# A change to a kernel

A Trainium2 kernel in Tile. Each change is traced through the code before it is run; then its result is given, and at the end why.

## The inputs

From the reference program:

~~~python
D_MODEL = 1024
BATCH = 1
SEQ = 1024
DEPTH = 1
PLE_DIM = 256
RMS_EPS = 1e-6
RWKV_HEADS = 8
RWKV_HEAD_DIM = 64
RWKV_WIDTH = RWKV_HEADS * RWKV_HEAD_DIM
DECAY_LORA = 64
AAA_LORA = 64
GATE_LORA = 128
GN_EPS = 64e-5
RWKV_COLS = 3 * RWKV_WIDTH + DECAY_LORA + AAA_LORA + GATE_LORA
DIFF_HEADS = 4
DIFF_HEAD_DIM = 64
DIFF_QK_WIDTH = DIFF_HEADS * 2 * DIFF_HEAD_DIM
DIFF_V_DIM = 2 * DIFF_HEAD_DIM
DIFF_V_WIDTH = DIFF_HEADS * DIFF_V_DIM
DIFF_COLS = 2 * DIFF_QK_WIDTH + DIFF_V_WIDTH
ROPE_THETA = 10000.0
Q_BLOCK = 128
GATE_COLS = 2 * D_MODEL
IN_COLS = RWKV_COLS + DIFF_COLS + GATE_COLS
N_GROUPS = 4
EXPERTS_PER_GROUP = 8
N_EXPERTS = N_GROUPS * EXPERTS_PER_GROUP
TOP_K = 2
EXPERT_FF = 512
ROW_BLOCK = 128
kernel_name = 'hybrid_rwkv7_diffattn_hmoe_block'
~~~

The reference program's inputs, by name, type and shape:

~~~text
x: float32 [1, 1024, 1024]
p: float32 [1, 1, 1024, 256]
norm_mix: float32 [1, 1024]
w_in: float32 [1, 1024, 5376]
rwkv_mu: float32 [1, 1792]
rwkv_w0: float32 [1, 512]
rwkv_w2: float32 [1, 64, 512]
rwkv_a0: float32 [1, 512]
rwkv_a2: float32 [1, 64, 512]
rwkv_g2: float32 [1, 128, 512]
rwkv_k_k: float32 [1, 512]
rwkv_k_a: float32 [1, 512]
rwkv_r_k: float32 [1, 8, 64]
rwkv_ln_w: float32 [1, 512]
rwkv_ln_b: float32 [1, 512]
q_norm: float32 [1, 64]
k_norm: float32 [1, 64]
lambda_q1: float32 [1, 64]
lambda_k1: float32 [1, 64]
lambda_q2: float32 [1, 64]
lambda_k2: float32 [1, 64]
subln_w: float32 [1, 128]
w_branch_rwkv: float32 [1, 512, 1024]
w_branch_diff: float32 [1, 512, 1024]
w_out: float32 [1, 1024, 1024]
norm_ffn: float32 [1, 1024]
w_group: float32 [1, 1024, 4]
b_group: float32 [1, 4]
w_expert_router: float32 [1, 1024, 32]
b_expert_router: float32 [1, 32]
w_gate: float32 [1, 32, 1024, 512]
w_up: float32 [1, 32, 1024, 512]
w_down: float32 [1, 32, 512, 1024]
norm_ple: float32 [1, 1024]
w_ple_gate: float32 [1, 1024, 1024]
w_ple_proj: float32 [1, 256, 1024]
~~~

## The kernel

This version passes the check below. Parts that the changes do not touch are left out, as marked.

~~~python
import math
from contextlib import ExitStack
from itertools import chain
import concourse.bass as bass
import concourse.tile as tile
from concourse import mybir
import concourse._compat as _compat
def _warn_once_fixed(msg, *args, **kwargs):
    pass
_compat.warn_once_per_call_stack = _warn_once_fixed
_compat.log.warn_once_per_call_stack = _warn_once_fixed
try:
    bass.log.warn_once_per_call_stack = _warn_once_fixed
except Exception:
    pass
F32 = mybir.dt.float32
F32R = mybir.dt.float32r
I32 = mybir.dt.int32
AF = mybir.ActivationFunctionType
OP = mybir.AluOpType
AX = mybir.AxisListType
PSUM = bass.MemoryType.PSUM
DRAM = bass.MemoryType.DRAM
S = 1024
D = 1024
NT = S // 128
KT = D // 128
W = 512
RC = 1792
DC = 1536
NH = 8
EPS = 1e-6
GN_EPS = 64e-5
NEG = -3.0e38
C0 = math.exp(-0.5)
LAM_INIT = 0.8 - 0.6
NE = 32
FF = 512
def bcast_rows(ap, n, parts=128, off=0):
    return bass.AP(tensor=ap.tensor, offset=ap.offset + off, ap=[[0, parts], [1, n]])
class Kern:
    def __init__(self, ctx, tc, A, out, dbg=None):
        self.ctx, self.tc, self.nc, self.A, self.out = ctx, tc, tc.nc, A, out
        self.dbg = dbg or {}
        self.ovat, self.npre = 17, 5
        self.flush = (self.ovat, NE - 1)
        self.pre, self.bigat = (0, 1, 1, 1, 1, 1, 2, 2), 1
        self.nearly, self.nhold = 0, 4
        self.w2seq = "sog sol sog l ogy l l l l"
        self.hv = 1
        self.atn, self.w1gap, self.w1n, self.fln = 2.6, 3, 1.5, 0.6
    def pool(self, name, bufs=1, space=None, ctx=None, side="left"):
        kw = {"reuse_waits": "tile", "side": side} if space is None else {"space": space}
        return (ctx or self.ctx).enter_context(self.tc.tile_pool(name=name, bufs=bufs, **kw))
    def mm3(self, ps, lh, ll, rh, rl, start, stop):
        mm = self.nc.tensor.matmul
        mm(ps, lh, rh, start=start, stop=False)
        mm(ps, lh, rl, start=False, stop=False)
        mm(ps, ll, rh, start=False, stop=stop)
    def split(self, hi, lo, src, scale=None, after=None):
        nc = self.nc
        if scale is None:
            a = nc.scalar.activation(hi, src, AF.Copy)
            b = nc.vector.tensor_tensor(lo, src, hi.bitcast(F32), op=OP.subtract)
            if after is not None:
                self.issue_after(a, after[0])
                self.issue_after(b, after[1])
        else:
            nc.scalar.activation(hi, src, AF.Copy, scale=scale)
            nc.vector.scalar_tensor_tensor(lo, src, scale, hi.bitcast(F32), op0=OP.mult, op1=OP.subtract)
    def rsqrt(self, pool, x, n, tag):
        nc = self.nc
        y = pool.tile([128, n], F32, name=tag + "y", tag=tag + "y")
        t = pool.tile([128, n], F32, name=tag + "t", tag=tag + "t")
        yi, xi = y.bitcast(I32), x.bitcast(I32)
        nc.vector.tensor_scalar(yi, xi, 1, None, op0=OP.arith_shift_right)
        nc.vector.tensor_scalar(yi, yi, -1.0, float(0x5F3759DF), op0=OP.mult, op1=OP.add)
        for _ in range(3):
            nc.vector.tensor_mul(t, y, y)
            nc.vector.scalar_tensor_tensor(t, t, -0.5, x, op0=OP.mult, op1=OP.mult)
            nc.vector.scalar_tensor_tensor(y, t, 1.5, y, op0=OP.add, op1=OP.mult)
        return y
    def consts(self):
        nc, A = self.nc, self.A
        cp = self.pool("consts")
        self.cp = cp
        jp = cp.tile([128, 128], F32, name="jp")
# ... lines 88 to 90 left out
        ident = cp.tile([128, 128], F32, name="ident")
        nc.vector.tensor_scalar(ident, jp, 0.0, None, op0=OP.is_equal)
        self.ident = ident
        self.mask = cp.tile([128, 512], F32, name="gmask")
        for b in range(4):
            nc.vector.tensor_scalar(self.mask[:, b * 128:(b + 1) * 128], jp, 0.0, None,
                                    op0=OP.is_ge if b % 2 else OP.is_gt)
    def wkv_consts(self, cp):
        nc, A = self.nc, self.A
        jp = self.jp
        pidx = cp.tile([128, 1], F32, name="pidx")
        nc.gpsimd.iota(pidx, pattern=[[0, 1]], base=0, channel_multiplier=1,
                       allow_small_or_imprecise_dtypes=True)
        self.ht = cp.tile([128, 2], F32, name="ht")
        nc.vector.tensor_scalar(self.ht[:, 0:1], pidx, 64.0, -C0, op0=OP.is_ge, op1=OP.mult)
        nc.vector.tensor_scalar(self.ht[:, 1:2], pidx, 64.0, -C0, op0=OP.is_lt, op1=OP.mult)
        self.tmat = cp.tile([128, 128], F32, name="tmat")
        nc.vector.tensor_scalar(self.tmat, self.mask[:, 128:256], -C0, None, op0=OP.mult)
        nc.vector.tensor_scalar(self.tmat, self.tmat, self.ht[:, 1:2], None, op0=OP.subtract)
        self.mu = cp.tile([128, RC], F32, name="mu")
        nc.sync.dma_start(self.mu, bcast_rows(A["rwkv_mu"], RC))
        self.wa0 = cp.tile([128, 2 * W], F32, name="wa0")
# ... lines 113 to 115 left out
        self.wa2 = cp.tile([128, W], F32, name="wa2")
        nc.sync.dma_start(self.wa2[:64], A["rwkv_w2"][0])
        nc.sync.dma_start(self.wa2[64:], A["rwkv_a2"][0])
        self.g2 = cp.tile([128, W], F32, name="g2")
        nc.sync.dma_start(self.g2, A["rwkv_g2"][0])
    def wkv_rows(self, cp, names):
        for nm in names:
            t = cp.tile([128, W], F32, name=nm)
            self.nc.sync.dma_start(t, bcast_rows(self.A["rwkv_" + nm], W))
            setattr(self, nm, t)
    def stage_a(self, q, mid):
        nc, A = self.nc, self.A
        nm = q.tile([128, D], F32, name="nmix")
        xs = []
        ss = q.tile([128, NT], F32, name="xss")
        sq = q.tile([128, D], F32, name="xsq")
        for t in range(NT):
            x = q.tile([128, D], F32, name=f"xt{t}")
# ... lines 134 to 148 left out
    def transpose_split(self, src, hi, lo, n, off):
        nc = self.nc
        for b in range(0, n, 4):
            ps = self.ps.tile([128, 4, 128], F32, name="tp", tag="sb"[b // 4], bufs=3)
            for i in range(4):
                nc.tensor.transpose(ps[:, i, :], src[:, (b + i) * 128:(b + i + 1) * 128], self.ident)
            self.split(hi[:, b:b + 4, off:off + 128], lo[:, b:b + 4, off:off + 128], ps)
    def load_w(self, src, c0, n):
        nc = self.nc
        hi = self.wp.tile([128, KT, 256], F32R, name="whi", bufs=2)
        lo = self.wp.tile([128, KT, 256], F32R, name="wlo", bufs=2)
        for b in range(2):
            raw = self.wp.tile([128, KT // 2, 256], F32, name="wraw", bufs=1)
            ks = slice(4 * b, 4 * b + 4)
            nc.sync.dma_start(raw, src[b * 512:(b + 1) * 512, c0:c0 + n].rearrange("(k p) n -> p k n", p=128))
            self.split(hi[:, ks], lo[:, ks], raw)
        return hi, lo
    def inproj_tok(self, w, dst, row0, dcol):
        nc = self.nc
        hi, lo = w
        for t2 in range(NT // 2):
            ps = self.ps.tile([128, 2, 256], F32, name="pj", tag="a", bufs=2)
# ... lines 171 to 177 left out
            ev = self.wp.tile([128, 2, 256], F32, name="pjev", bufs=2)
# ... lines 179 to 182 left out
    def rwkv_setup(self):
        nc = self.nc
        q = self.wk
        self.ln_w = q.tile([128, W], F32, name="ln_w")
        nc.sync.dma_start(self.ln_w, bcast_rows(self.A["rwkv_ln_w"], W))
        self.Sb = []
        for i in range(2):
            s = q.tile([128, 4, 128], F32, name=f"S{i}", tag=f"S{i}", bufs=1)
# ... lines 191 to 193 left out
        for i in range(2):
            if i == 0:
                a = q.tile([128, NH, 128], F32, name=f"Xd{i}", tag=f"Xd{i}", bufs=1)
                nc.gpsimd.memset(a, 0.0)
                self.Xd.append(a)
            b = q.tile([128, NH, 128], F32, name=f"XT{i}", tag=f"XT{i}", bufs=1)
            nc.gpsimd.memset(b, 0.0)
            self.XdT.append(b)
    def rwkv_prep(self, c):
        nc, q = self.nc, self.wq
        T = lambda n, shape, bufs=1: q.tile(shape, F32, name=n, tag=n, bufs=bufs)
        R = lambda n: q.tile([128, W], F32, name=n, tag="row", bufs=self.rowb)
        P = T(f"P{c % 2}", [128, RC], 1)
        nc.sync.dma_start(P, self.prd[c * 128 + 1:c * 128 + 129, :])
        Q = T("Q", [128, RC], 1)
# ... lines 209 to 219 left out
        pl = self.ps.tile([128, 512], F32, name="pl", tag="b", bufs=3)
# ... lines 221 to 226 left out
        for i in range(2):
            pu = self.ps.tile([128, W], F32, name="pu", tag="s", bufs=3)
# ... lines 229 to 231 left out
        nc.scalar.activation(ua, ua, AF.Tanh, scale=0.5)
        nc.vector.tensor_scalar(ua, ua, 0.5, 0.5, op0=OP.mult, op1=OP.add)
        sg, a = ua[:, 0, :], ua[:, 1, :]
        pg = self.ps.tile([128, W], F32, name="pg", tag="s", bufs=3)
# ... lines 236 to 239 left out
        pc = self.ps.tile([128, W], F32, name="pc", tag="s", bufs=3)
# ... lines 241 to 245 left out
        nc.scalar.activation(iv, pc, AF.Exp, scale=-1.0)
        nc.vector.scalar_tensor_tensor(ee, sg, C0, pc, op0=OP.mult, op1=OP.add)
        nc.scalar.activation(ee, ee, AF.Exp)
        pt = self.ps.tile([128, 4, 2], F32, name="pt", tag="s", bufs=3)
# ... lines 250 to 267 left out
        be = R("be")
        ka = R("ka")
        nc.gpsimd.tensor_tensor(be, kk, a, op=OP.mult)
# ... lines 271 to 285 left out
        AR = T("AR", [128, 4, 2, 128])
        BK = T("BK", [128, 4, 2, 128])
        n = 0
        for dst, srcs in ((AR, (al, rh)), (BK, (be, ka))):
            for half in range(2):
                ps = self.ps.tile([128, 2, 2, 128], F32, name="ptr", tag="b", bufs=3)
# ... lines 292 to 301 left out
        LT = T("LT", [128, NH, 128])
        for hb in range(2):
            ps = self.ps.tile([128, 4, 128], F32, name="pLT", tag="b", bufs=3)
# ... lines 305 to 317 left out
    def rwkv_gram(self, c, R):
        nc, q = self.nc, self.wk
        T = lambda n, shape, bufs=1: q.tile(shape, F32, name=n, tag=n, bufs=bufs)
        AR = T("AR", [128, 4, 2, 128], 2)
        BK = T("BK", [128, 4, 2, 128], 1)
# ... lines 323 to 328 left out
        XT = T("LT", [128, NH, 128], 1)
        nc.sync.dma_start(XT, self.sp["LT"][c])
        G = T("G", [128, NH, 3, 128], self.gb)
# ... lines 332 to 334 left out
        for h in range(NH):
# ... lines 336 to 338 left out
            ps = self.ps.tile([128, 3, 128], F32, name="pG", tag="s", bufs=3)
# ... lines 340 to 344 left out
    def rwkv_inv(self, c4, q, tag, bufs):
        nc = self.nc
        T = lambda n, shape, bufs=1: q.tile(shape, F32, name=n, tag=n, bufs=bufs)
        cs = slice(4 * c4, 4 * c4 + 4)
        big = lambda: T(tag, [128, 2, W], bufs).rearrange("p a n -> p (a n)").rearrange("p (i j) -> p i j", i=32)
        L = big()
        nc.sync.dma_start(L, self.ld[cs].rearrange("c h b s t -> (c h b) s t"))
        X = big()
# ... lines 353 to 366 left out
    def rwkv_levels(self, c, R):
        nc, q = self.nc, self.wk
        T = lambda n, shape, bufs=1: q.tile(shape, F32, name=n, tag=n, bufs=bufs)
        LT = R["LT"]
# ... lines 371 to 376 left out
        mm = nc.tensor.matmul
        Q = T("Q32", [128, NH, 32])
        ps = self.ps.tile([128, NH, 32], F32, name="pQ", tag="s", bufs=3)
# ... lines 380 to 386 left out
        ps = self.ps.tile([128, 2, NH, 32], F32, name="pQ2", tag="s", bufs=3)
# ... lines 388 to 397 left out
        Q = T("Q64", [128, NH, 64])
        ps = self.ps.tile([128, NH, 64], F32, name="pQ3", tag="s", bufs=3)
# ... lines 400 to 404 left out
        ps = self.ps.tile([128, NH, 64], F32, name="pQ4", tag="s", bufs=3)
# ... lines 406 to 410 left out
    def rwkv_step(self, c, R):
        nc, q = self.nc, self.wk
        T = lambda n, shape, bufs=1: q.tile(shape, F32, name=n, tag=n, bufs=bufs)
        G, AR, v, be, ka = R["G"], R["AR"], R["v"], R["be"], R["ka"]
        XT = self.XdT[c % 2]
        So, Sn = self.Sb[c % 2], self.Sb[(c + 1) % 2]
        mm = nc.tensor.matmul
# ... lines 418 to 420 left out
        ps = self.ps.tile([128, W], F32, name="pR", tag="b", bufs=3)
# ... lines 422 to 431 left out
        ps = self.ps.tile([128, W], F32, name="pS", tag="b", bufs=3)
# ... lines 433 to 439 left out
        if c < NT - 1:
# ... lines 441 to 443 left out
            ps = self.ps.tile([128, 4, 128], F32, name="pD", tag="b", bufs=3)
# ... lines 445 to 457 left out
    def rwkv_out(self, c, R):
        nc, q = self.nc, self.wk
        T = lambda n, shape, bufs=1: q.tile(shape, F32, name=n, tag=n, bufs=bufs)
        G, AR, v, sa = R["G"], R["AR"], R["v"], R["sa"]
        So = self.Sb[c % 2]
        mm = nc.tensor.matmul
        py = self.ps.tile([128, W], F32, name="pY", tag="b", bufs=3)
# ... lines 465 to 474 left out
        nc.vector.tensor_reduce(mn, h3(py), axis=AX.X, op=OP.add)
# ... lines 476 to 491 left out
        ps = self.ps.tile([128, 4, 128], F32, name="tpo", tag="b", bufs=3)
# ... lines 493 to 499 left out
    def attn_consts(self, cp):
        nc, A = self.nc, self.A
        self.cneg = cp.tile([128, 512], F32, name="cneg")
        nc.gpsimd.memset(self.cneg, 0.0)
        nc.vector.tensor_scalar(self.cneg[:, 384:512], self.jp, 0.0, NEG, op0=OP.is_gt, op1=OP.mult)
        cs = cp.tile([128, NT, 128], F32, name="cs", tag="at1", bufs=1)
        nc.sync.dma_start(cs, A["rope"].rearrange("(t p) n -> p t n", p=128))
        gq = cp.tile([128, 2, 64], F32, name="gq")
# ... lines 508 to 510 left out
        self.cg = cp.tile([128, NT, 2, 64], F32, name="cg")
        self.sgn = cp.tile([128, NT, 2, 64], F32, name="sgn")
# ... lines 513 to 519 left out
        lv = cp.tile([128, 4, 64], F32, name="lv")
        for i, nm in enumerate(("lambda_q1", "lambda_k1", "lambda_q2", "lambda_k2")):
            nc.sync.dma_start(lv[:, i], bcast_rows(A[nm], 64))
        lp = cp.tile([128, 2, 64], F32, name="lp")
        nc.vector.tensor_mul(lp[:, 0], lv[:, 0], lv[:, 1])
        nc.vector.tensor_mul(lp[:, 1], lv[:, 2], lv[:, 3])
        le = cp.tile([128, 2], F32, name="le")
        nc.vector.tensor_reduce(le, lp, axis=AX.X, op=OP.add)
        nc.scalar.activation(le, le, AF.Exp)
        self.nlam = cp.tile([128, 1], F32, name="nlam")
        nc.vector.tensor_sub(self.nlam, le[:, 1:2], le[:, 0:1])
        nc.vector.tensor_scalar(self.nlam, self.nlam, -LAM_INIT, None, op0=OP.add)
        self.sub = cp.tile([128, 128], F32, name="subw")
        nc.sync.dma_start(self.sub, bcast_rows(A["subln_w"], 128))
        nc.vector.tensor_scalar(self.sub, self.sub, 1.0 - LAM_INIT, None, op0=OP.mult)
    def attn_pre(self, h, b, qk):
        nc, q = self.nc, self.at
        T = lambda n, shape, bufs=1: q.tile(shape, F32, name=n, tag=n, bufs=bufs)
# ... lines 538 to 565 left out
    def attn_stack(self, qk, st):
        nc, q = self.nc, self.at
        T = lambda n, shape, bufs=1, dt=F32: q.tile(shape, dt, name=n, tag=n, bufs=bufs)
        Q = [T(f"Qs{c}", [128, S], 1, F32R) for c in range(2)]
        KH = [T(f"Kh{c}", [128, S], 1, F32R) for c in range(2)]
        KL = [T(f"Kl{c}", [128, S], 1, F32R) for c in range(2)]
        st.update(Q=Q, KH=KH, KL=KL)
        for b in range(2):
            bs = slice(b * 512, (b + 1) * 512)
            for c in range(2):
                for i in range(2):
                    ps = self.ps.tile([128, 4, 128], F32, name="tpa", tag="b", bufs=3)
# ... lines 578 to 590 left out
    def attention(self):
        nc, q = self.nc, self.at
        T = lambda n, shape, bufs=1, dt=F32: q.tile(shape, dt, name=n, tag=n, bufs=bufs)
        def load(h):
            qk = T("qk", [128, NT, 2, 128])
            return qk, chain(self.attn_pre(h, 0, qk), self.attn_pre(h, 1, qk))
        qk, pre = load(0)
# ... lines 598 to 629 left out
    def attn_scores(self, t, Q, KH, KL):
        nc, q = self.nc, self.at
        T = lambda n, shape, bufs=1: q.tile(shape, F32, name=n, tag=n, bufs=bufs)
# ... lines 633 to 635 left out
        for c in range(2):
            pss = []
            mx = T("mx", [128, 4], 6)
            for b in range(nb):
                w = min(512, n - b * 512)
                ps = self.ps.tile([128, 512], F32, name="sc", tag="s", bufs=3)
                qs, ks = slice(t * 128, (t + 1) * 128), slice(b * 512, b * 512 + w)
                nc.tensor.matmul(ps[:, :w], Q[c][:, qs], KH[c][:, ks], start=True, stop=False)
                nc.tensor.matmul(ps[:, :w], Q[c][:, qs], KL[c][:, ks], start=False, stop=True)
                if b < nb - 1:
                    nc.vector.tensor_reduce(mx[:, 0:1], ps[:, :w], axis=AX.X, op=OP.max)
                else:
                    nc.vector.tensor_tensor_reduce(ps[:, :w], ps[:, :w], self.cneg[:, 512 - w:], 1.0,
                                                   mx[:, 0:1] if b else NEG, OP.add, OP.max, mx[:, 1:2])
                pss.append((ps, w))
            nc.vector.tensor_scalar(mx[:, 1:2], mx[:, 1:2], -1.0, None, op0=OP.mult)
# ... lines 652 to 666 left out
    def attn_values(self, t, late, v, oh, os):
        nc, q = self.nc, self.at
        T = lambda n, shape, bufs=1: q.tile(shape, F32, name=n, tag=n, bufs=bufs)
# ... lines 670 to 672 left out
        for b in range(nb):
            m = min(4, t + 1 - 4 * b)
            ps = self.ps.tile([128, 4, 128], F32, name="tpb", tag="b", bufs=3)
# ... lines 676 to 679 left out
        po = self.ps.tile([128, 128], F32, name="po", tag="b", bufs=3)
        for kt in range(t + 1):
            nc.tensor.matmul(po, aT[:, kt, :], v[:, kt, :], start=(kt == 0), stop=(kt == t))
        nc.scalar.activation(oh[:, t, :], po, AF.Copy, scale=rc[:, 0:1])
        sq = T("osq", [128, 128], 2)
        nc.scalar.activation(sq, oh[:, t, :], AF.Square, accum_out=os[:, t:t + 1])
    def gates(self, w, b):
        nc = self.nc
        hi, lo = w
        for j in range(2):
            for half in range(2):
                ps = self.ps.tile([128, 512], F32, name="pg8", tag="a", bufs=2)
# ... lines 692 to 695 left out
                ev = self.wp.tile([128, 512], F32, name="pjev", bufs=2)
                nc.scalar.activation(ev, ps, AF.Tanh, scale=0.5)
                r = b * 256 + j * 128
                nc.scalar.dma_start(self.gd[r:r + 128, half * 512:half * 512 + 512], ev)
                yield
    def branch(self, i, half, oT, md):
        nc, q = self.nc, self.bp
        T = lambda n, shape, bufs=1, dt=F32: q.tile(shape, dt, name=n, tag=n, bufs=bufs)
        w = self.A[("w_branch_rwkv", "w_branch_diff")[i]]
        for j in range(KT):
            raw = T("braw", [128, 4, 128], 2)
            nc.sync.dma_start(raw, w[0, :, j * 128:(j + 1) * 128].rearrange("(k p) n -> p k n", p=128))
            wh = T("bwh", [128, 4, 128], 2, F32R)
            wl = T("bwl", [128, 4, 128], 2, F32R)
            self.split(wh, wl, raw)
            gt = T("bgt", [128, 512], 2)
            r = i * D + j * 128
            nc.sync.dma_start(gt, self.gd[r:r + 128, half * 512:half * 512 + 512])
            ps = self.ps.tile([128, 512], F32, name="pbr", tag="a", bufs=2)
            for k in range(4):
                self.mm3(ps, wh[:, k, :], wl[:, k, :], oT[0][:, k, :], oT[1][:, k, :], start=(k == 0), stop=(k == 3))
            if i:
                nc.vector.scalar_tensor_tensor(md[j // 4][:, j % 4, :], gt, 1.0, ps, op0=OP.add, op1=OP.mult)
            else:
                m = T("btm", [128, 512], 2)
                nc.vector.scalar_tensor_tensor(m, gt, 1.0, ps, op0=OP.add, op1=OP.mult)
# ... lines 722 to 724 left out
    def branch_diff(self, half, pool, md):
        nc = self.nc
        oT = [pool.tile([128, 4, 512], F32R, name=f"od{z}", tag=f"od{z}", bufs=1) for z in "hl"]
        for t in range(4):
            o = self.bp.tile([128, W], F32, name="orow", tag="orow", bufs=2)
            nc.sync.dma_start(o, self.od[half * 512 + t * 128:half * 512 + (t + 1) * 128, :])
            ps = self.ps.tile([128, 4, 128], F32, name="tpd", tag="a", bufs=2)
# ... lines 732 to 736 left out
        yield from self.branch(1, half, oT, md)
    def load_big(self, src, hi, lo):
        for k in range(0, KT, 2):
            raw = self.wdma(src, k, 2, D).rearrange("p (k n) -> p k n", k=2)
            for i in range(2):
                self.split(hi[:, k + i, :], lo[:, k + i, :], raw[:, i, :])
            yield
    def moe_consts(self, cp):
        nc, A = self.nc, self.A
        self.nffn = cp.tile([128, D], F32, name="nffn")
        nc.sync.dma_start(self.nffn, bcast_rows(A["norm_ffn"], D))
        self.wr = cp.tile([128, KT, 36], F32, name="wr")
        nc.sync.dma_start(self.wr[:, :, 0:4], A["w_group"][0].rearrange("(k p) n -> p k n", p=128))
        nc.sync.dma_start(self.wr[:, :, 4:36], A["w_expert_router"][0].rearrange("(k p) n -> p k n", p=128))
        nfc = cp.tile([128, KT], F32, name="nfc")
        nc.sync.dma_start(nfc, A["norm_ffn"][0].rearrange("(k p) -> p k", p=128))
        nc.vector.tensor_tensor(self.wr, self.wr, nfc[:, :, None].to_broadcast([128, KT, 36]), op=OP.mult)
        self.br = cp.tile([128, 36], F32, name="br")
        nc.sync.dma_start(self.br[:, 0:4], bcast_rows(A["b_group"], 4))
        nc.sync.dma_start(self.br[:, 4:36], bcast_rows(A["b_expert_router"], 32))
        self.desc4 = cp.tile([128, 4], F32, name="desc4")
        nc.vector.tensor_scalar(self.desc4, self.io128[:, :4], -1.0, 4.0, op0=OP.mult, op1=OP.add)
        self.desc8 = cp.tile([128, 8], F32, name="desc8")
        nc.vector.tensor_scalar(self.desc8, self.io128[:, :8], -1.0, 8.0, op0=OP.mult, op1=OP.add)
        self.ustr = cp.tile([128, 128], F32, name="ustr")
        nc.vector.tensor_scalar(self.ustr, self.jp, 0.0, None, op0=OP.is_gt)
    def out_proj(self, t, md, mm, w_hi, w_lo):
        nc, q = self.nc, self.rp
        T = lambda n, shape, bufs=1, dt=F32: q.tile(shape, dt, name=n, tag=n, bufs=bufs)
        rows = slice(t * 128, (t + 1) * 128)
        x = T("x2", [128, D], 3)
        nc.sync.dma_start(x, self.A["x"][0, rows, :])
        m_hi = mm.tile([128, KT, 128], F32R, name="mhi", tag="mhi", bufs=2)
        m_lo = mm.tile([128, KT, 128], F32R, name="mlo", tag="mlo", bufs=2)
        o = (t % 4) * 128
        for i in range(2):
            self.split(m_hi[:, 4 * i:4 * i + 4, :], m_lo[:, 4 * i:4 * i + 4, :], md[i][:, :, o:o + 128], scale=0.5)
        o = 0
        for b in range(2):
            ps = self.ps.tile([128, 512], F32, name="pox", tag="a", bufs=2)
# ... lines 777 to 781 left out
        self.x2st = nc.sync.dma_start(self.x2d[rows, :], x)
        if "x2" in self.dbg:
            nc.sync.dma_start(self.dbg["x2"][rows, :], x)
        h2 = mm.tile([128, D], F32, name="h2", tag="h2", bufs=2)
        ss = T("rss", [128, 1], 2)
        nc.scalar.activation(h2, x, AF.Square, accum_out=ss)
        nc.vector.tensor_scalar(ss, ss, 1.0 / D, EPS, op0=OP.mult, op1=OP.add)
        r = self.rsqrt(q, ss, 1, "rr")
        nc.vector.scalar_tensor_tensor(h2, x, r, self.nffn, op0=OP.mult, op1=OP.mult)
        self.h2st = nc.sync.dma_start(self.h2d[rows, :], h2)
        hT = mm.tile([128, KT, 128], F32, name="h2T", tag="h2T", bufs=2)
        for b in range(2):
            ps = self.ps.tile([128, 4, 128], F32, name="tpr", tag="b", bufs=3)
            for i in range(4):
                k = 4 * b + i
                nc.tensor.transpose(ps[:, i, :], x[:, k * 128:(k + 1) * 128], self.ident)
            nc.scalar.activation(hT[:, 4 * b:4 * b + 4, :], ps, AF.Copy)
        pl = self.ps.tile([128, 36], F32, name="plg", tag="b", bufs=3)
        for k in range(KT):
            nc.tensor.matmul(pl, hT[:, k, :], self.wr[:, k, :], start=(k == 0), stop=(k == KT - 1))
        lg = T("lg", [128, 36], 2)
        nc.vector.scalar_tensor_tensor(lg, pl, r, self.br, op0=OP.mult, op1=OP.add)
        yield
        m = T("gm", [128, 8], 2)
        V = nc.vector
# ... lines 807 to 823 left out
        for i in range(2):
            src = es[:, 2 * i]
            V.tensor_reduce(m[:, 6 + i:7 + i], src, axis=AX.X, op=OP.max)
            V.scalar_tensor_tensor(es[:, 4], src, m[:, 6 + i:7 + i], self.desc8, op0=OP.is_equal, op1=OP.mult)
            V.tensor_reduce(m[:, 0:1], es[:, 4], axis=AX.X, op=OP.max)
            V.tensor_scalar(es[:, 5], es[:, 4], m[:, 0:1], None, op0=OP.is_equal)
# ... lines 830 to 842 left out
        pp = self.ps.tile([128, 32], F32, name="ppos", tag="b", bufs=3)
        nc.tensor.matmul(pp, self.ustr, ms, start=True, stop=(t == 0))
        if t:
            nc.tensor.matmul(pp, self.ones, self.mrun, start=False, stop=True)
        tmp = T("ptmp", [128, 2, 32], 2)
        V.tensor_tensor(tmp, oh[:, t], pp[:, None, :].to_broadcast([128, 2, 32]), op=OP.mult)
        V.tensor_reduce(self.pos[:, t], tmp, axis=AX.X, op=OP.add)
        for i in range(2):
            rid = T("rid", [128, 1], 2)
            V.tensor_scalar(rid, self.tokid, 2.0, float(t * 256 + i + 1), op0=OP.mult, op1=OP.add)
            P = T("ponehot", [128, 128], 2)
            R = T("rtab", [128, 32], 2)
# ... lines 855 to 857 left out
        if t == 0:
            V.tensor_copy(self.mrun, ms)
        else:
            V.tensor_add(self.mrun, self.mrun, ms)
    def ids_of(self, ps, ids, nb):
        V = self.nc.vector
        f = self.rt.tile([128, 32], F32, name="tabf", tag="tabf", bufs=2)[:, :nb]
        V.tensor_scalar(f, ps, 0.5, 8192.0, op0=OP.is_le, op1=OP.mult)
        V.scalar_tensor_tensor(f, ps, -1.0, f, op0=OP.add, op1=OP.add)
        V.tensor_copy(ids[:, 0], f)
        return V.tensor_scalar(ids[:, 1], ids[:, 0], 1, None, op0=OP.arith_shift_right)
    def overflow(self, q):
        nc, V = self.nc, self.nc.vector
        T = lambda n, shape, bufs=1, dt=F32: q.tile(shape, dt, name=n, tag=n, bufs=bufs)
# ... lines 872 to 920 left out
        for g in range(2):
            P = T("owr", [128, 8, 128])
            R = T("rtab", [128, 8, 16])
# ... lines 924 to 935 left out
            if g == 0:
                V.tensor_copy(acc, ps)
            else:
                V.tensor_add(acc, acc, ps)
        self.ids_of(acc, self.ido, 16)
    def weights(self, e):
        return [self.A[n][0, e] for n in ("w_gate", "w_up", "w_down")]
    def raw(self, dt=F32):
        n = self.nraw % (self.prb + 4)
        self.nraw += 1
        if n >= self.prb:
            return self.mdtile((n - self.prb) // 2, dt)
        return self.ep.tile([128, 2 * D], dt, name="ewp", tag="ewp", bufs=self.prb)
    def mdtile(self, i, dt=F32):
        return self.mdp.tile([128, 2 * D], dt, name=f"md{i}", tag=f"md{i}", bufs=2)
    def wdma(self, src, k, kn, cn, raw=None, after=None, sync=False):
        if raw is None:
            raw = self.raw()
        ld = self.nc.sync.dma_start(raw.rearrange("p (k n) -> p k n", n=cn), src[k * 128:(k + kn) * 128, :]
                                    .rearrange("(k p) n -> p k n", p=128))
        if after is not None:
            self.issue_after(ld, after, sync)
        return raw
    def issue_after(self, a, b, sync=False):
        C = mybir.DependencyClass
        self.tc.add_manual_dep(a.ins, b.ins.name, mybir.DependencyInfo(C.Sync if sync else C.NoSync,
                                                                      mybir.DependencyReason.DATA), reason="order")
    def wload(self, src, k, kn, cn, raw=None, pre="e", scale=None, pool=False):
        if raw is None:
            own = None if pre == "e" else self.xp.tile([128, kn * cn], F32, name="owr", tag="owr", bufs=1)
            raw = self.wdma(src, k, kn, cn, own)
        q, n = (self.wsp, self.hib) if pre == "e" else (self.xp, 1)
        w = [q.tile([128, kn * cn], F32R, name=pre + "w" + z, tag=pre + "w" + z, bufs=n) for z in "hl"]
        if scale is None:
            if pool:
                self.nc.gpsimd.tensor_copy(w[0], raw)
                self.nc.gpsimd.tensor_tensor(w[1], raw, w[0].bitcast(F32), op=OP.subtract)
            else:
                self.split(*w, raw, after=(self.lastexp, self.lastid) if pre == "e" else None)
        else:
            for i in range(kn):
                cs = slice(i * cn, (i + 1) * cn)
                self.split(w[0][:, cs], w[1][:, cs], raw[:, cs], scale=scale[:, i:i + 1])
        return [a.rearrange("p (k n) -> p k n", n=cn) for a in w]
    def moe_psum(self):
        t = lambda n, tag, b: self.ps.tile([128, 512], F32, name=n, tag=tag, bufs=b)
        self.pgu = [[t("pg0", "a", 2), t("pu0", "a", 2)], [t("pg1", "s", 3), t("pu1", "s", 3)]]
        self.pey = [t("pey0", "b", 3), t("pey1", "b", 3)]
        self.ptp = [t("ptp0", "s", 3), t("ptp1", "b", 3)]
        self.ntp = 0
    def tp4(self, src, b, n=4):
        ps = self.ptp[self.ntp % 2].rearrange("p (a n) -> p a n", a=4)[:, :n, :]
        self.ntp += 1
        for i in range(n):
            k = n * b + i
            self.nc.tensor.transpose(ps[:, i, :], src[:, k * 128:(k + 1) * 128], self.ident)
        return ps
    def et(self, n, shape, dt=F32):
        return self.xp.tile(shape, dt, name="e" + n, tag="e" + n, bufs=2)
    def expert_x(self, tid):
        xg = self.xg[self.nblk % 2]
        self.nblk += 1
        self.lastx = self.nc.gpsimd.indirect_dma_start(out=xg, out_offset=None, in_=self.h2d,
                                          in_offset=bass.IndirectOffsetOnAxis(ap=tid, axis=0),
                                          bounds_check=S - 1, oob_is_err=False)
        xh = self.et("xh", [128, KT, 128], F32R)
        xl = self.et("xl", [128, KT, 128], F32R)
        for b in range(2):
            self.split(xh[:, 4 * b:4 * b + 4, :], xl[:, 4 * b:4 * b + 4, :], self.tp4(xg, b))
        return xh, xl
    def expert_up(self, x, P, ws, k0):
        for w, ps in zip(ws, P):
            hi, lo = w
            for i in range(hi.shape[1]):
                k = k0 + i
                self.mm3(ps, x[0][:, k, :], x[1][:, k, :], hi[:, i, :], lo[:, i, :],
                         start=(k == 0), stop=(k == KT - 1))
    def expert_act(self, P):
        ac = self.et("ac", [128, FF])
        self.nc.scalar.activation(ac, P[0], AF.Silu)
        self.nc.vector.tensor_mul(ac, ac, P[1])
        return ac
    def expert_down(self, ac, rid, ws):
# ... lines 1019 to 1023 left out
        for hi, lo in ws:
            kn = hi.shape[1]
            for b in range(2):
                cs = slice(b * 512, (b + 1) * 512)
                for i in range(kn):
                    self.mm3(self.pey[b], ah[:, k + i, :], al[:, k + i, :], hi[:, i, cs], lo[:, i, cs],
                             start=(k + i == 0), stop=(k + i == 3))
            k += kn
        for b in range(2):
            self.nc.scalar.activation(y[:, b * 512:(b + 1) * 512], self.pey[b], AF.Copy)
        return self.nc.gpsimd.indirect_dma_start(out=self.yd, out_offset=bass.IndirectOffsetOnAxis(ap=rid, axis=0),
                                                 in_=y, in_offset=None, bounds_check=2 * S - 1, oob_is_err=False)
    def weight_order(self):
        up, down, order = [], [], []
        for e in range(NE):
            wg, wu, wd = self.weights(e)
            up.append([(w, k, 4, FF) for k in (0, 4) for w in (wg, wu)])
            down.append([(wd, k, 2, D) for k in (0, 2)])
        for e in range(NE):
            order += up[e][:2]
            if e and e - 1 not in self.flush:
                order += down[e - 1]
            order += up[e][2:]
            if e in self.flush:
                order += down[e]
        return order
    def experts(self, raws, early, between):
        order = self.weight_order()
        hold = {}
        load = lambda n: self.wdma(*order[n], after=hold.get(n), sync=True)
        raws = list(raws)
        done = 0
        def weight():
            nonlocal done
            if not raws:
                raws.append(load(done))
            done += 1
            raw = raws.pop(0)
            return early.pop(0) if early else self.wload(*order[done - 1], raw)
        sent, prev = [], None
        def down():
            e, ac = prev
            st = self.expert_down(ac, self.ids[:, 0, e:e + 1], (weight() for _ in range(2)))
            for s in sent:
                self.tc.declare_no_dep(st.ins, s.ins, reason="rows of other assignments")
            sent.append(st)
            self.lasty = st
        for e in range(NE):
            x = self.expert_x(self.ids[:, 1, e:e + 1])
            P = self.pgu[e % 2]
            if not e:
                hold.update({n: self.lastx for n in range(len(raws), len(raws) + self.nhold)})
            self.expert_up(x, P, (weight() for _ in range(2)), 0)
            if prev is not None:
                down()
            self.expert_up(x, P, (weight() for _ in range(2)), 4)
            prev = e, self.expert_act(P)
            if e in self.flush:
                down()
                prev = None
                if e < NE - 1:
                    hold.update({n: sent[-1] for n in range(done + self.npre, done + 9)})
                    raws += [load(n) for n in range(done, done + 9)]
            between(e)
    def overflow_loop(self):
        nc, tc, A = self.nc, self.tc, self.A
        n = nc.values_load(self.ebi[0:1, 16:17], min_val=0, max_val=15)
        with tc.For_i(0, n, 1) as i:
            e = nc.values_load(self.ebi[0:1, bass.ds(i, 1)], engines=[mybir.EngineType.SP],
                               min_val=0, max_val=NE - 1)
            nc.vector.tensor_copy(self.idc, self.ido[:, :, bass.ds(i, 1)].rearrange("p a b -> p (a b)"))
            wg, wu, wd = [A[nm][0, bass.ds(e, 1)].rearrange("o k n -> (o k) n") for nm in ("w_gate", "w_up", "w_down")]
            x = self.expert_x(self.idc[:, 1:2])
            for k in range(0, KT, 2):
                self.expert_up(x, self.pgu[0], (self.wload(w, k, 2, FF, pre="o") for w in (wg, wu)), k)
            self.expert_down(self.expert_act(self.pgu[0]), self.idc[:, 0:1],
                             (self.wload(wd, k, 1, D, pre="o") for k in range(4)))
    def ple_proj(self):
        nc, A = self.nc, self.A
        rows = lambda t: t.rearrange("p (k n) -> p k n", k=2)
        raw = rows(self.wdma(A["w_ple_proj"][0], 0, 2, D))
        for i in range(2):
            self.wdma(A["p"][0, 0], 4 * i, 4, 256, self.xg[i])
        wh, wl = [rows(self.raw(F32R)) for _ in range(2)]
        for k in range(2):
            self.split(wh[:, k, :], wl[:, k, :], raw[:, k, :])
        self.wpg = [self.wdma(A["w_ple_gate"][0], 2 * i, 2, D) for i in range(4)]
        out = []
        for t in range(NT):
            ps = self.tp4(self.xg[t // 4], t % 4, 2)
            ph = self.et("ah", [128, 4, 128], F32R)[:, 0:2, :]
            pl = self.et("al", [128, 4, 128], F32R)[:, 0:2, :]
            self.split(ph, pl, ps)
            if t < 6 and t % 2 == 0:
                o = rows(self.raw())
            elif t >= 6:
                o = self.ow("hl"[t - 6]).rearrange("p (k n) -> p k n", k=1)
            for b in range(2):
                cs = slice(b * 512, (b + 1) * 512)
                ps = self.ps.tile([128, 512], F32, name="ppp", tag="a", bufs=2)
                for k in range(2):
                    self.mm3(ps, ph[:, k, :], pl[:, k, :], wh[:, k, cs], wl[:, k, cs], start=(k == 0), stop=(k == 1))
                nc.scalar.activation(o[:, t % 2 if t < 6 else 0, cs], ps, AF.Copy)
            out.append(o[:, t % 2 if t < 6 else 0])
        return out
    def ow(self, z):
        return self.xp.tile([128, D], F32, name="ow" + z, tag="ow" + z, bufs=1)
    def final_load(self, t):
        x = self.et("ye", [128, D]) if t % 3 else self.ow("r")
        y = self.raw().rearrange("p (k n) -> p k n", k=2)
        ld = self.nc.sync.dma_start(x, self.x2d[t * 128:(t + 1) * 128, :])
        self.nc.sync.dma_start(y, self.yd[t * 256:(t + 1) * 256, :].rearrange("(p k) n -> p k n", k=2))
        if t:
            self.issue_after(ld, self.lasty, sync=True)
        return x, y
    def final(self, t, w, pp, x, y):
        nc, pool = self.nc, self.xp
        T = lambda n, shape, bufs=1, dt=F32: pool.tile(shape, dt, name=n, tag=n, bufs=bufs)
# ... lines 1142 to 1153 left out
        hl = self.et("xl", [128, KT, 128], F32R)
        for b in range(2):
            ps = self.ps.tile([128, 4, 128], F32, name="tpf", tag="b", bufs=3)
# ... lines 1157 to 1160 left out
        for b in range(2):
            cs = slice(b * 512, (b + 1) * 512)
            ps = self.ps.tile([128, 512], F32, name="pfg", tag="a", bufs=2)
# ... lines 1164 to 1172 left out
def advance(g):
    return next(g, StopIteration) is not StopIteration
def rope_const():
    import numpy as np
    inv = (np.float32(10000.0) ** (-np.arange(0, 64, 2, dtype=np.float32) / np.float32(64))).astype(np.float32)
    ang = np.arange(S, dtype=np.float32)[:, None] * inv[None, :]
    c, s = np.cos(ang), np.sin(ang)
    return np.ascontiguousarray(np.concatenate([c, c, -s, s], axis=1).astype(np.float32))
def CONSTS():
    return {"rope": rope_const()}
def build(tc, A, out, dbg=None):
    with ExitStack() as ctx:
        K = Kern(ctx, tc, A, out, dbg)
        nc = tc.nc
        K.ps = K.pool("psum", 1, PSUM)
        dr = K.pool("dram", 1, DRAM)
        dt = lambda n, shape, d=F32: dr.tile(shape, d, name=n)
        K.prd = dt("prd", [S + 1, RC])
        K.pdd = dt("pdd", [S, DC])
        K.ld = dt("ld", [NT, NH, 4, 32, 32])
        K.xd = dt("xd", [NT, NH, 4, 32, 32])
        K.sp = {"LT": dt("spLT", [NT, 128, NH, 128]), "AR": dt("spAR", [NT, 128, 4, 2, 128]), "BK": dt("spBK", [NT, 128, 4, 2, 128]),
                "rows": dt("sprows", [NT, 128, 5, W])}
        K.spi = {"v": 0, "be": 1, "ka": 2, "vb": 3, "g": 4}
        K.gd = dt("gd", [2 * D, S])
        K.od = dt("od", [S, W])
        K.x2d = dt("x2d", [S, D])
        K.h2d = dt("h2d", [S, D])
        K.yd = dt("yd", [2 * S, D])
        K.consts()
        rt = K.pool("rt")
        K.rt = rt
        K.oh = rt.tile([128, NT, 2, NE], F32, name="oh_all")
        K.wt = rt.tile([128, NT, 2], F32, name="wt")
        K.pos = rt.tile([128, NT, 2], F32, name="pos")
        K.mrun = rt.tile([128, NE], F32, name="mrun")
        K.ids = rt.tile([128, 2, 32], I32, name="ids")
        K.ido = rt.tile([128, 2, 16], I32, name="ido")
        K.idc = rt.tile([128, 2], I32, name="idc")
        K.ebi = rt.tile([128, 17], I32, name="ebi")
        K.hd = rt.tile([128, NT, 4, 2], F32, name="hd")
        K.io128 = rt.tile([128, 128], F32, name="io128")
        nc.gpsimd.iota(K.io128, pattern=[[1, 128]], base=0, channel_multiplier=0,
                       allow_small_or_imprecise_dtypes=True)
        K.ones = rt.tile([128, 128], F32, name="ones")
        nc.vector.memset(K.ones, 1.0)
        K.tokid = rt.tile([128, 1], F32, name="tokid")
        nc.gpsimd.iota(K.tokid, pattern=[[0, 1]], base=0, channel_multiplier=1,
                       allow_small_or_imprecise_dtypes=True)
        win = A["w_in"][0]
        L, R = ExitStack(), ExitStack()
        LP = ExitStack()
        hp = K.pool("hT", ctx=LP)
        K.hT_hi = [hp.tile([128, KT, 512], F32R, name=f"hh{i}") for i in range(2)]
        K.hT_lo = [hp.tile([128, KT, 512], F32R, name=f"hl{i}") for i in range(2)]
        K.wp = K.pool("wp", ctx=LP)
# ... lines 1229 to 1236 left out
        K.at = K.pool("at", ctx=R, side="right")
        K.attn_consts(K.at)
        def dense():
            for n, (kind, b) in enumerate(order):
# ... lines 1241 to 1245 left out
                elif kind == "d":
                    g = K.inproj_tok(ws[n], K.pdd, 0, b * 256)
                else:
                    g = K.gates(ws[n], b)
                for _ in g:
                    yield
        def w1():
# ... lines 1253 to 1255 left out
            zt = K.wq.tile([128, RC], F32, name="Q", tag="Q", bufs=1)
# ... lines 1257 to 1270 left out
        def w2():
# ... lines 1272 to 1274 left out
            for c in range(-1, NT + 1):
                gen["o"] = gen.get("y", iter(()))
                gen["s"] = K.rwkv_step(c, Rs[c]) if 0 <= c < NT else iter(())
                gen["y"] = K.rwkv_out(c, Rs[c]) if 0 <= c < NT else iter(())
                gen["g"] = K.rwkv_gram(c + 1, Rs[c + 1]) if c + 1 < NT else iter(())
                gen["l"] = K.rwkv_levels(c + 1, Rs[c + 1]) if c + 1 < NT else iter(())
                for grp in K.w2seq.split():
                    for z in grp:
# ... lines 1283 to 1291 left out
        def pump(g, n):
            K.credit += n
            while K.credit >= 1:
                K.credit -= 1
                if not advance(g):
                    return False
            return True
        gen, n, K.credit = K.attention(), 0, 0
        for _ in dense():
# ... lines 1301 to 1311 left out
        for _ in gen:
# ... lines 1313 to 1316 left out
        K.mdp = K.pool("md", side="right")
        md = [[K.mdtile(i).rearrange("p (k n) -> p k n", k=4) for _ in range(2)] for i in range(2)]
        ob = [K.pool("ob1", ctx=B1, side="right")]
        K.bp = K.pool("bp", ctx=B1, side="right")
        ob.insert(0, K.pool("ob0", ctx=B2, side="right"))
        K.orT = [[ob[i].tile([128, 4, 512], F32R, name=f"or{i}{z}") for z in "hl"] for i in range(2)]
        K.gb = 2
        K.wk = K.pool("wk", ctx=LP)
# ... lines 1325 to 1327 left out
        K.credit = 0
# ... lines 1329 to 1331 left out
        for _ in chain(fill, late):
# ... lines 1333 to 1335 left out
        K.ep = K.pool("ep")
        wop = K.pool("wop", ctx=L)
        w_hi = wop.tile([128, KT, D], F32R, name="woh")
        w_lo = wop.tile([128, KT, D], F32R, name="wol")
        K.prb, K.nraw = 5, 0
        order = K.weight_order()
        raws = []
        big = K.load_big(A["w_out"][0], w_hi, w_lo)
        for i, _ in enumerate(K.branch(0, 1, K.orT[1], md[1])):
            if i >= K.bigat:
                advance(big)
        for _ in big:
            pass
        K.nraw = 0
        B1.close()
        K.rp = K.pool("rp", ctx=R, side="right")
        K.moe_consts(K.rp)
        K.ptab = K.ps.tile([128, NE], F32, name="ptab", tag="s", bufs=3)
        prev = iter(())
        for t in range(NT):
# ... lines 1356 to 1358 left out
            prev = g
            for _ in range(K.pre[t]):
                raws.append(K.wdma(*order[len(raws)], after=K.x2st if t < NT - 1 else K.h2st))
        L.close()
        K.wsp = K.pool("wsp", ctx=L)
        K.hib = 4
        early = [K.wload(*order[i], raws[i], pool=True) for i in range(K.nearly)]
        advance(prev)
        K.lastid = K.ids_of(K.ptab, K.ids, 32)
        R.close()
        K.xp = K.pool("xp", ctx=L)
        K.xg = [K.xp.tile([128, D], F32, name=f"xg{i}") for i in range(2)]
        K.nblk = 0
        K.nple = K.xp.tile([128, KT], F32, name="nple")
        nc.sync.dma_start(K.nple, A["norm_ple"][0].rearrange("(k p) -> p k", p=128))
        for t in K.xg:
            nc.gpsimd.memset(t, 0.0)
        K.moe_psum()
        ovf = K.overflow(K.xp)
        def between(e):
            if e >= 2:
                advance(ovf)
            if e == K.ovat:
                K.overflow_loop()
        K.experts(raws, early, between)
        pp = K.ple_proj()
        w = [K.wload(A["w_ple_gate"][0], 2 * i, 2, D, K.wpg[i], scale=K.nple[:, 2 * i:2 * i + 2]) for i in range(4)]
        pre = [K.final_load(0), K.final_load(1)]
        for t in range(NT):
            if t + 2 < NT:
                pre.append(K.final_load(t + 2))
            K.final(t, w, pp[t], *pre[t])
        L.close()
_INS = ["x", "p", "norm_mix", "w_in", "rwkv_mu", "rwkv_w0", "rwkv_w2", "rwkv_a0", "rwkv_a2", "rwkv_g2",
        "rwkv_k_k", "rwkv_k_a", "rwkv_r_k", "rwkv_ln_w", "rwkv_ln_b", "q_norm", "k_norm",
        "lambda_q1", "lambda_k1", "lambda_q2", "lambda_k2", "subln_w", "w_branch_rwkv",
        "w_branch_diff", "w_out", "norm_ffn", "w_group", "b_group", "w_expert_router",
        "b_expert_router", "w_gate", "w_up", "w_down", "norm_ple", "w_ple_gate", "w_ple_proj"]
def kernel(**inputs):
    import numpy as np
    import concourse.bacc as bacc
    from concourse.bass_utils import run_bass_kernel_spmd
    nc = bacc.Bacc("TRN2", target_bir_lowering=False, num_devices=1)
    arrays, args = {}, {}
    for name in _INS:
        arrays[name] = np.ascontiguousarray(inputs[name])
    arrays.update(CONSTS())
    for name, a in arrays.items():
        args[name] = nc.dram_tensor(f"in_{name}_dram", a.shape, mybir.dt.from_np(a.dtype), kind="ExternalInput").ap()
    out = nc.dram_tensor("out_0_dram", (S, D), F32, kind="ExternalOutput").ap()
# ... lines 1409 to 1413 left out
~~~

## The check

Each version is built for the chip and then run in the instruction-level simulator with its race detector on. The run must end, and the outputs must be finite and agree with the reference within bounds. A version can fail by a data race, a semaphore race, a deadlock, NaN or inf, wrong values, a read of memory that it has not written, or a refusal by the build. The simulator fills memory that was never written with NaN and refuses most reads of bytes that still belong to an earlier tile. Tile gives a tile its slot at its first write; tiles of one tag take their slots in the order in which the code first writes them, while other ready work may be reordered; a deadlock over slots is found when the kernel is built. The race detector takes semaphore waits and drains, with what follows from them, as order. Queue order serves between TensorE's matmuls and transposes, except in the row-tile case below; on another engine it does not order a compute instruction's write after an earlier compute instruction's read, whatever the distance. It also counts as data races, when nothing orders them, two engines on one PSUM bank and 32-partition quadrant, reads included; two matmuls from different row tiles of one tiling mode into one bank and quadrant; and two Pool instructions in which different Q7 cores both read or both write the same 16 partitions, the cores being counted from each operand's start partition. A wait on an engine's compute instruction covers its earlier compute instructions. Most reads of SBUF or PSUM bytes last written under another tensor's name are refused, padding included.

## Change 1, to the kernel above

~~~diff
--- before.py
+++ after.py
@@ -1361,7 +1361,7 @@
                 raws.append(K.wdma(*order[len(raws)], after=K.x2st if t < NT - 1 else K.h2st))
         L.close()
         K.wsp = K.pool("wsp", ctx=L)
-        K.hib = 4
+        K.hib = 3
         early = [K.wload(*order[i], raws[i], pool=True) for i in range(K.nearly)]
         advance(prev)
         K.lastid = K.ids_of(K.ptab, K.ids, 32)
~~~

### Trace

1. The diff has one hunk, in `build`: `K.hib = 4` becomes `K.hib = 3`. It sets the slot count `n` in `wload` for `pre == "e"`, so tags `ewh` and `ewl` in pool `wsp`, each tile `[128, kn*cn]` F32R. No PSUM bank, hand-written semaphore, shape or index is touched.

2. Space. Each tile is 2048 × 4 = 8 KiB per partition (kn 4 × cn 512, or kn 2 × cn 1024). Two tags drop from 4 × 8 to 3 × 8 KiB each, 64 to 48 KiB. The pool only shrinks, so no refusal for room can come from here.

3. Who reads `hib`? The printed line is `q, n = (self.wsp, self.hib) if pre == "e" else (self.xp, 1)`. The overflow loop passes `pre="o"`, taking `xp` with one slot, and is untouched. The callers with the default `pre` are `early`, `weight()` in `experts`, and the `w = [...]` list after `ple_proj`.

4. `early`: `range(K.nearly)` with `self.nearly, self.nhold = 0, 4` is empty. It closes there.

5. Expert phase: do more than three pairs have to be live at once? `expert_up` runs `for w, ps in zip(ws, P)` over a generator, so pair 0 is written, then used by four `mm3` groups into `P[0]`, and only then does `next(ws)` write pair 1. For e = 0 that gives pairs 0 and 1 (k0 = 0), then 2 and 3 (k0 = 4). Pair 3 takes pair 0's slot, whose last readers are the k = 0..3 matmuls issued earlier in code. Those need only `x` and pair 0.
For e = 1 the order is up, up, down(0) with `for hi, lo in ws`, again one pair at a time, then up, up. In the middle (e = 17, in `flush`) two more down pairs follow, and the same holds. At e = 31 the last down pairs are consumed before `down()` returns. Every release precedes the next need in code order, so three slots only reduce overlap here.

6. Does the manual order from `after=(self.lastexp, self.lastid)` close a loop with the smaller ring? Those edges make a split wait behind earlier instructions. `lastid` is the `ids_of` result, before any expert. `lastexp` is set in a left-out line, so nothing is claimed about it beyond that.

7. The tail list: `w = [K.wload(A["w_ple_gate"][0], 2 * i, 2, D, K.wpg[i], scale=K.nple[:, 2 * i:2 * i + 2]) for i in range(4)]`. This is a list, not a generator. Each call makes one `eww`-style pair, namely one `ewh` and one `ewl` of 2 × 1024 elements. With i = 0, 1, 2 the three slots of each tag fill, as earlier expert tiles are released after their matmuls. With i = 3 a fourth tile is first written by `self.split(w[0][:, cs], ...)` and needs the slot of the i = 0 tile.

8. When is the i = 0 tile released? After all of its accessors. The list goes whole into `K.final(t, w, pp[t], *pre[t])` for t = 0..7. The four entries cover k = 0..7 of `w_ple_gate`, the full KT = 8 contraction of 1024. The matmul lines of `final` are left out, but the signature hands all four entries to every t, and a product over D needs all of them. So the i = 0 tile's last reader is in `final(7)`.

9. Does that close a cycle? The i = 3 tile's write waits for the matmuls of t = 7 on `w[0]`. `final(0)` needs `w[3]` to finish its `pfg` groups. `pfg` is PSUM tag `a` with `bufs=2`, and each t makes two (`for b in range(2)`), so t = 1's first `pfg` needs t = 0's to be released, which needs them completed with `w[3]`. Hence t = 7 waits on t = 0, t = 0 waits on `w[3]`, and `w[3]` waits on t = 7. Reordering ready work cannot help: tiles of tag `a` take slots in code order.
With four slots, i = 3 had its own slot and no such wait existed.

10. Could the builder instead overwrite the i = 0 tile early, giving wrong values? A slot passes on only when its holder's accessors are done, and all are traced before scheduling, so there is a wait rather than a stale read.

11. Weighing: the expert phase works with three slots, and space improves. The ple gate weights need four pairs alive together and have three slots, a cycle on every schedule. The forecast is a slot deadlock found while the kernel is built. The only unseen link is the matmul code inside `final`.

Verdict before the run: it deadlocks (chance of passing: 3 in 100).

### Result

The version deadlocked.

~~~text
DeadlockException: Deadlock detected!
Tile ewh_16608 (needed by I-16610, InstActivation from kernel.py::69) is waiting for a slot of tag 'ewh' (without tag= or offset=, a tile's tag is its name) of pool 'wsp' (bufs=3); all of that tag's slots are held by ewh_16590, ewh_16596, ewh_16602.
Tile ewp_16914 (needed by I-16916, InstDMACopy from kernel.py::1135) is waiting for a slot of tag 'ewp' (without tag= or offset=, a tile's tag is its name) of pool 'ep' (bufs=5); all of that tag's slots are held by ewp_16407, ewp_16415, ewp_16460, ewp_16505, ewp_16615.
Tile pfg_16757 (needed by I-16758, InstMatmult from kernel.py::57) is waiting for a slot of tag 'a' of pool 'psum' (bufs=2); all of that tag's slots are held by pfg_16660, pfg_16689.
Tile fry_16728 (needed by I-16730, InstTensorScalarPtr from kernel.py::76) is waiting for a slot of tag 'fry' (without tag= or offset=, a tile's tag is its name) of pool 'xp' (bufs=1); all of that tag's slots are held by fry_16631.
Tile fss_16919 (needed by I-16920, InstActivation from kernel.py::1150) is waiting for a slot of tag 'fss' (without tag= or offset=, a tile's tag is its name) of pool 'xp' (bufs=2); all of that tag's slots are held by fss_16725, fss_16822.
Tile exh_16838 (needed by I-16845, InstActivation from kernel.py::63) is waiting for a slot of tag 'exh' (without tag= or offset=, a tile's tag is its name) of pool 'xp' (bufs=2); all of that tag's slots are held by exh_16644, exh_16741.
Tile tpf_16944 (needed by I-16945, InstMatmult from kernel.py::1159) is waiting for a slot of tag 'b' of pool 'psum' (bufs=3); all of that tag's slots are held by tpf_16840, tpf_16847, tpf_16937.
If the tiles on a line above must be live at the same time, raise bufs= for their tag or give some of them another tag.
  line 1409, in kernel: with tile.TileContext(nc, schedule_with_timeline_sim=True) as tc:
~~~

## Why change 1 failed

Another version passed the same check. Against the failing version (the hunks that bear on the fault; 3 others are left out):

~~~diff
--- before.py
+++ after.py
@@ -960,12 +960,15 @@
         C = mybir.DependencyClass
         self.tc.add_manual_dep(a.ins, b.ins.name, mybir.DependencyInfo(C.Sync if sync else C.NoSync,
                                                                       mybir.DependencyReason.DATA), reason="order")
-    def wload(self, src, k, kn, cn, raw=None, pre="e", scale=None, pool=False):
+    def wload(self, src, k, kn, cn, raw=None, pre="e", scale=None, pool=False, ring=False):
         if raw is None:
             own = None if pre == "e" else self.xp.tile([128, kn * cn], F32, name="owr", tag="owr", bufs=1)
             raw = self.wdma(src, k, kn, cn, own)
         q, n = (self.wsp, self.hib) if pre == "e" else (self.xp, 1)
-        w = [q.tile([128, kn * cn], F32R, name=pre + "w" + z, tag=pre + "w" + z, bufs=n) for z in "hl"]
+        if ring:
+            w = [self.raw(F32R) for _ in range(2)]
+        else:
+            w = [q.tile([128, kn * cn], F32R, name=pre + "w" + z, tag=pre + "w" + z, bufs=n) for z in "hl"]
         if scale is None:
             if pool:
                 self.nc.gpsimd.tensor_copy(w[0], raw)
@@ -1337,7 +1340,7 @@
         wop = K.pool("wop", ctx=L)
         w_hi = wop.tile([128, KT, D], F32R, name="woh")
         w_lo = wop.tile([128, KT, D], F32R, name="wol")
-        K.prb, K.nraw = 5, 0
+        K.prb, K.nraw = 7, 0
         order = K.weight_order()
         raws = []
         big = K.load_big(A["w_out"][0], w_hi, w_lo)
@@ -1382,7 +1385,7 @@
                 K.overflow_loop()
         K.experts(raws, early, between)
         pp = K.ple_proj()
-        w = [K.wload(A["w_ple_gate"][0], 2 * i, 2, D, K.wpg[i], scale=K.nple[:, 2 * i:2 * i + 2]) for i in range(4)]
+        w = [K.wload(A["w_ple_gate"][0], 2 * i, 2, D, K.wpg[i], scale=K.nple[:, 2 * i:2 * i + 2], ring=i == 3) for i in range(4)]
         pre = [K.final_load(0), K.final_load(1)]
         for t in range(NT):
             if t + 2 < NT:
~~~

`K.hib = 3` gives tags `ewh` and `ewl` three slots each. In the expert phase one pair is used up at a time, so three suffice. After `ple_proj`, the list `w = [K.wload(A["w_ple_gate"][0], 2 * i, 2, D, K.wpg[i], ...) for i in range(4)]` makes four pairs, and `K.final(t, w, pp[t], *pre[t])` receives all four for every t. The fourth tile, `ewh_16608`, finds the slots held by `ewh_16590`, `ewh_16596` and `ewh_16602`. Those are released only after their last readers, likely in the last `final`. An early `final` cannot finish without the fourth pair, so its PSUM tiles stay held: `pfg_16757` waits on `pfg_16660` and `pfg_16689`. The `fry`, `fss`, `exh`, `tpf` and `ewp` lines are likely queued behind the same stop. The rule that slots of a tag pass on only when released comes from the message. With four slots each pair had its own.

The repair keeps `hib` at 3 and passes `ring=i == 3`, so `wload` takes the last pair from `self.raw(F32R)`. Raising `prb` from 5 to 7 enlarges the ring that serves it. This cures the cycle; whether the `prb` increase is itself required was not run.

On a chip. The build stops while the instructions are being ordered, so no program exists and nothing reaches a chip.

The trace in hindsight. The forecast was right. Steps 7 to 9 decided it: a list of four pairs against three slots, all handed to each `final`. The message confirms `ewh` with bufs=3 held by three tiles, and `pfg` on tag `a` with bufs=2 held by two.

Step 7 slips with "`eww`-style pair", corrected in the same sentence to `ewh` and `ewl`. The arithmetic stands: 2048 × 4 bytes is 8 KiB per tile, and two tags fall from 64 to 48 KiB.

Steps 8 and 9 rested on the left-out matmul lines of `final`, and step 6 left `lastexp` open. The stuck tile comes from the gate weights, so the result shows the expert loads were not what stopped.

To carry over. When a tag's slot count is lowered, check every caller of that tag for the largest set alive at once: here a generator needs one pair at a time, while a list comprehension elsewhere keeps four alive through a whole loop.
